# A change to a kernel

A Trainium2 kernel in Tile. Each change is traced through the code before it is run; then its result is given, and at the end why.

## The inputs

From the reference program:

~~~python
D_MODEL = 2048
BATCH = 1
SEQ = 256
DEPTH = 2
MLA_HEADS = 8
MLA_NOPE = 128
MLA_ROPE = 64
MLA_QK = MLA_NOPE + MLA_ROPE
MLA_V = 128
MLA_Q_RANK = 512
MLA_KV_RANK = 512
MLA_WIDTH = MLA_HEADS * MLA_V
ROPE_THETA = 10000.0
Q_BLOCK = 128
SGU_GROUPS = 8
SGU_CHUNK = 128
SGU_WIDTH = 1024
SGU_GROUP_DIM = SGU_WIDTH // SGU_GROUPS
GLA_HEADS = 4
GLA_DK = 128
GLA_DV = 256
GLA_GATE_RANK = 16
GLA_TAU = 16.0
GLA_CHUNK = 128
GLA_WIDTH = GLA_HEADS * GLA_DV
N_BRANCH = 3
BRANCH_WIDTH = 1024
EPS = 1e-6
IN_SIZES = (MLA_Q_RANK, MLA_KV_RANK, MLA_ROPE, MLA_WIDTH,
            SGU_WIDTH, SGU_WIDTH, SGU_WIDTH,
            GLA_HEADS * GLA_DK, GLA_HEADS * GLA_DK, GLA_WIDTH, GLA_GATE_RANK, GLA_WIDTH,
            N_BRANCH * D_MODEL)
IN_COLS = sum(IN_SIZES)
IN_SPLITS = tuple(int(c) for c in np.cumsum(IN_SIZES)[:-1])
kernel_name = "hybrid_mla_sgu_gla_gated_merge"
_drawn_inputs = setup_inputs
def setup_inputs(seed: int = 0) -> dict:
    key = jax.random.key(seed)
    ks = jax.random.split(key, 20)
    f32 = jnp.float32
    def nrm(k, shape, fan_in, mult=1.0):
        return jax.random.normal(k, shape, f32) * (fan_in ** -0.5) * mult
    def gain(k, shape):
        return 1.0 + 0.02 * jax.random.normal(k, shape, f32)
    x = jax.random.normal(ks[0], (BATCH, SEQ, D_MODEL), f32)
    offset = jax.random.randint(ks[1], (BATCH, 1), 0, SEQ, dtype=jnp.int32)
    positions = (offset + jnp.arange(SEQ, dtype=jnp.int32)[None, :]).astype(jnp.int32)
    return {
        "x": x,
        "positions": positions,
        "norm_g": gain(ks[2], (DEPTH, D_MODEL)),
        "w_in": nrm(ks[3], (DEPTH, D_MODEL, IN_COLS), D_MODEL),
        "mla_cq_norm": gain(ks[4], (DEPTH, MLA_Q_RANK)),
        "mla_ckv_norm": gain(ks[5], (DEPTH, MLA_KV_RANK)),
        "mla_w_uq": nrm(ks[6], (DEPTH, MLA_Q_RANK, MLA_HEADS * MLA_QK), MLA_Q_RANK),
        "mla_w_ukv": nrm(ks[7], (DEPTH, MLA_KV_RANK, MLA_HEADS * (MLA_NOPE + MLA_V)), MLA_KV_RANK),
        "mla_q_norm": gain(ks[8], (DEPTH, MLA_QK)),
        "mla_k_norm": gain(ks[9], (DEPTH, MLA_QK)),
        "sgu_v_norm": gain(ks[10], (DEPTH, SGU_WIDTH)),
        "sgu_w_s": nrm(ks[11], (DEPTH, SGU_GROUPS, SGU_CHUNK, SGU_CHUNK), SGU_CHUNK),
        "sgu_b_s": 1.0 + 0.02 * jax.random.normal(ks[12], (DEPTH, SGU_GROUPS, SGU_CHUNK), f32),
        "gla_w_a2": nrm(ks[13], (DEPTH, GLA_GATE_RANK, GLA_HEADS * GLA_DK), GLA_GATE_RANK),
        "gla_b_a": 0.1 * jax.random.normal(ks[14], (DEPTH, GLA_HEADS * GLA_DK), f32),
        "gla_o_norm": gain(ks[15], (DEPTH, GLA_DV)),
        "w_branch": nrm(ks[16], (DEPTH, N_BRANCH, BRANCH_WIDTH, D_MODEL), BRANCH_WIDTH),
        "w_out": nrm(ks[17], (DEPTH, D_MODEL, D_MODEL), D_MODEL, 0.5),
    }
def setup_inputs(seed=0):
    import zlib
    import numpy as np
    out = dict(_drawn_inputs(seed))
    spreads = {}
    factors = {'norm_g': 4.987,
     'mla_cq_norm': 8.0,
     'mla_ckv_norm': 8.0,
     'mla_q_norm': 8.0,
     'mla_k_norm': 8.0,
     'sgu_v_norm': 8.0,
     'sgu_b_s': 8.0,
     'gla_b_a': 5.994,
     'gla_o_norm': 8.0}
    for name, (base, spread) in spreads.items():
        noise = np.random.default_rng([zlib.crc32(name.encode()), seed]).standard_normal(out[name].shape)
        drawn = base * np.exp(spread * noise) if base else spread * noise
        out[name] = __import__('jax').numpy.asarray(drawn.astype(out[name].dtype))
    for name, factor in factors.items():
        out[name] = (out[name] * factor).astype(out[name].dtype)
    return out
~~~

## The kernel

This version passes the check below. Parts that the changes do not touch are left out, as marked.

~~~python
from contextlib import ExitStack
import numpy as np
import concourse.bass as bass
import concourse.tile as tile
from concourse import mybir
from concourse._compat import with_exitstack
F32 = mybir.dt.float32
F32R = mybir.dt.float32r
I32 = mybir.dt.int32
AF = mybir.ActivationFunctionType
ALU = mybir.AluOpType
AX = mybir.AxisListType
P = 128
D = 2048
S = 256
NT = 2
DEPTH = 2
KT = D // P
NH = 8
EPS = 1e-6
SCALE = 192.0 ** -0.5
NEG = -3.0e38
GELU_C0 = 0.7978845608028654
GELU_C1 = 0.044715
SPLIT_OFF = 6000
_COL = dict(cq=0, ckv=512, kr=1024, za=1088, u=2112, v=3136, zb=4160, qc=5184, kc=5696,
            vc=6208, ar=7232, zc=7248, gate=8272)
class Weights:
    def __init__(self, nc, tc, pools, big, small):
        self.nc, self.tc = nc, tc
        self.raw, self.hi, self.lo = pools
        self.big, self.small = big, small
        self.nb = self.ns = 0
    def chunk(self, kts, ncols):
        nc, n = self.nc, kts * ncols
        if ncols == 512:
            src = self.big[self.nb]
            self.nb += 1
        else:
            src = self.small[self.ns]
            self.ns += 1
        step = 512 if ncols == 512 and self.nb <= 2 else n
        with self.tc.high_priority(offset=SPLIT_OFF):
            raw = self.raw.tile([P, 1024], F32, tag="wraw", name="wraw")
            hi = self.hi.tile([P, 1024], F32R, tag="whi", name="whi")
            lo = self.lo.tile([P, 1024], F32R, tag="wlo", name="wlo")
# ... lines 47 to 53 left out
def trunk(ctx: ExitStack, tc: tile.TileContext, a, out, taps=None):
    nc = tc.nc
    pool = lambda name, bufs, **k: ctx.enter_context(tc.tile_pool(name=name, bufs=bufs, **k))
    const = pool("const", 1)
    wraw, whi, wlo = pool("wraw", 4), pool("whi", 3), pool("wlo", 3)
    k8, k4, k2 = pool("k8", 12), pool("k4", 8), pool("k2", 5)
    sm = pool("sm", 2)
# ... lines 61 to 63 left out
    def t8(name, dt=F32):
        return k8.tile([P, 2048], dt, tag="k8", name=name)
    def t4(name, dt=F32):
        return k4.tile([P, 1024], dt, tag="k4", name=name)
    def t2(name, dt=F32):
        return k2.tile([P, 512], dt, tag="k2", name=name)
    def ts(name, n=16, bufs=None):
        return sm.tile([P, n], F32, tag=f"s_{name}", name=name, bufs=bufs)
    def pA(name="pA"):
        return psA.tile([P, 512], F32, tag="pA", name=name)
    def pB(name="pB"):
        return psB.tile([P, 512], F32, tag="pB", name=name)
    act = nc.scalar.activation
    V = nc.vector
    def load(name, shape, dt=F32):
        t = const.tile(list(shape), dt, name=f"c_{name}")
        nc.scalar.dma_start(t, a[name])
        return t
    neghalf = const.tile([P, 16], F32, name="neghalf")
    nc.gpsimd.memset(neghalf, -0.5)
    first_in = const.tile([P, 64 + S], F32, name="first_in")
    with tc.high_priority(offset=3 * SPLIT_OFF):
        act(const.tile([P, 16], F32, name="warm"), neghalf, AF.Tanh)
        nc.scalar.dma_start(first_in, a["gx"][:, 0:64 + S])
    gains = first_in[:, 0:64].rearrange("p (l i) -> p l i", l=DEPTH)
    def gain(l, i, n=1):
        return gains[:, l, i:i + n]
    def rsqrt(ss, n, inv, name):
        m = ts(f"m_{name}")
        V.tensor_scalar(m[:, :n], ss, inv, EPS, ALU.mult, ALU.add)
        r = ts(f"r_{name}")
        nc.gpsimd.tensor_tensor(r[:, :n], m[:, :n], neghalf[:, :n], ALU.pow)
        return r[:, :n]
    tabs = const.tile([P, DEPTH, 2, 2, NT, 64], F32, name="tabs")
    def rotary_tables():
        posf = const.tile([P, NT], F32, name="posf")
        V.tensor_copy(posf, pos_i)
        ang = const.tile([P, NT, 32], F32, name="ang")
        for t in range(NT):
            V.tensor_scalar(ang[:, t, :], invf, posf[:, t:t + 1], None, ALU.mult)
        turns = const.tile([P, NT, 32], F32, name="turns")
        BIG = 12582912.0
# ... lines 106 to 108 left out
        for bits in (8, 8, 8):
            e = int(np.floor(np.log2(two_pi)))
            c = np.floor(two_pi * 2.0 ** (bits - 1 - e)) / 2.0 ** (bits - 1 - e)
            parts.append(float(c))
            two_pi -= c
        parts.append(float(np.float32(two_pi)))
        for c in parts:
            V.scalar_tensor_tensor(ang, turns, -c, ang, ALU.mult, ALU.add)
        PI_LO = 3.1415925
        V.tensor_scalar(ang, ang, PI_LO, -PI_LO, ALU.min, ALU.max)
        sin = const.tile([P, NT, 32], F32, name="sin")
        cos = const.tile([P, NT, 32], F32, name="cos")
        act(sin, ang, AF.Sin)
        act(cos, ang, AF.Sin, scale=0.5)
        V.tensor_tensor(cos, cos, cos, ALU.mult)
        V.tensor_scalar(cos, cos, -2.0, 1.0, ALU.mult, ALU.add)
        for l in range(DEPTH):
            for j in range(2):
                g = rope_g[:, l, j, :]
                b = lambda s: g[:, s:s + 32].unsqueeze(1).broadcast_to([P, NT, 32])
                V.tensor_tensor(tabs[:, l, j, 0, :, 0:32], cos, b(0), ALU.mult)
                V.tensor_tensor(tabs[:, l, j, 0, :, 32:64], cos, b(32), ALU.mult)
                V.scalar_tensor_tensor(tabs[:, l, j, 1, :, 0:32], sin, -1.0, b(32), ALU.mult, ALU.mult)
                V.tensor_tensor(tabs[:, l, j, 1, :, 32:64], sin, b(0), ALU.mult)
    W = Weights(nc, tc, (wraw, whi, wlo), a["w_big"], a["w_small"])
    work, pending = [], set()
    def step():
        while work:
            try:
                next(work[0])
                return
            except StopIteration:
                work.pop(0)
    def pause(n):
        for _ in range(n):
            yield
    def finish():
        while work:
            step()
    def block(lhs, kts, before=None):
        acc = [pA(f"acc{t}") for t in range(NT)]
        for kt in range(0, kts, 2):
# ... lines 151 to 164 left out
    def narrow_block(lhs, kts, ncols):
        acc = pA("accT")
        for kt in range(0, kts, 8):
            hs, ls = W.chunk(8, ncols)
            for k, (wh, wl) in enumerate(zip(hs, ls)):
                xh, xl, of = lhs[kt + k]
                o = acc[0:ncols, 0:S]
                nc.tensor.matmul(o, wh, xh, start=kt + k == 0, stop=False)
                nc.tensor.matmul(o, wh, xl, start=False, stop=False)
                nc.tensor.matmul(o, wl, xh, start=False, stop=kt + k == kts - 1)
                step()
        return acc
    def split(hi, lo, src, scale):
        act(hi, src, AF.Copy, scale=scale)
        V.scalar_tensor_tensor(lo, src, scale, hi.bitcast(F32), ALU.mult, ALU.subtract)
    def hl(tiles):
        v = [(t.rearrange("p (h k s) -> p h k s", h=2, k=4), id(t)) for t in tiles]
        return [(t[:, 0, k, :], t[:, 1, k, :], of) for t, of in v for k in range(4)]
    def transpose2(src, b):
        p = pB("ptr")
        for k in range(2):
            for t in range(NT):
                nc.tensor.transpose(p[:, k * S + t * P:k * S + (t + 1) * P],
                                    src[:, t, (b + k) * P:(b + k + 1) * P], ident)
        return p
    def transpose_split(src, scale, name):
        dst = t8(name, F32R)
        pending.add(id(dst))
        dv = dst.rearrange("p (h k s) -> p h (k s)", h=2, k=4)
        def steps():
            yield from pause(4)
            for kk in range(0, 4, 2):
                p = transpose2(src, kk)
                if callable(scale):
                    for k in range(2):
                        c = slice((kk + k) * S, (kk + k + 1) * S)
                        split(dv[:, 0, c], dv[:, 1, c], p[:, k * S:(k + 1) * S], scale(kk + k))
                else:
                    c = slice(kk * S, (kk + 2) * S)
                    split(dv[:, 0, c], dv[:, 1, c], p, scale)
                if kk == 2:
                    pending.discard(id(dst))
                yield
        work.append(steps())
        return dst
# ... lines 210 to 212 left out
    def first_input(j, k0, k1):
        dv = xT[j].rearrange("p (h k s) -> p h k s", h=2, k=4)
        if (j, k0) == (0, 0):
            raw = first_in[:, 64:]
        else:
            raw = t4("xTraw")
            nc.scalar.dma_start(raw[:, k0 * S:k1 * S], a["gx"][:, 64 + (4 * j + k0) * S:64 + (4 * j + k1) * S])
        for k in range(k0, k1):
            split(dv[:, 0, k, :], dv[:, 1, k, :], raw[:, k * S:(k + 1) * S], gain(0, 4 * j + k))
    with tc.high_priority(offset=2 * SPLIT_OFF):
        first_input(0, 0, 1)
    def next_input(kt):
        for at, which in ((0, (0, 1, 4)), (2, (1, 0, 4)), (6, (2, 0, 4)), (10, (3, 0, 4))):
            if kt == at:
                with tc.high_priority(offset=SPLIT_OFF):
                    first_input(*which)
    ident = load("ident", (P, P))
    mask = load("mask", (P, 256))
    tri = load("tri", (P, P))
    lvl = load("lvl", (P, 7, 64), I32)
    invf = load("invf", (P, 32))
    pos_i = load("pos", (P, NT), I32)
    rope_g = load("rope_g", (P, DEPTH, 2, 64))
    tri16 = const.tile([P, P], F32, name="tri16")
    V.tensor_scalar(tri16, tri, 1.0 / 16.0, None, ALU.mult)
    x1 = [dram.tile([S, 512], F32, name=f"x1_{nb}") for nb in range(4)]
    for l in range(DEPTH):
        lhs = hl(xT)
        first = block(lhs, KT, next_input if l == 0 else None)
        if l == 0:
            ssx = ts("ssx")
            for t in range(NT):
                x0 = t8("x0")
                nc.sync.dma_start(x0, a["x"][t * P:(t + 1) * P, :])
                for j in range(4):
                    junk = t2("junk")
                    act(junk, x0[:, j * 512:(j + 1) * 512], AF.Square, accum_out=ssx[:, t * 4 + j:t * 4 + j + 1])
        ssr = ts("ssr")
        V.tensor_reduce(ssr[:, :NT], ssx[:, 0:8].rearrange("p (t j) -> p t j", t=NT), AX.X, ALU.add)
        r = rsqrt(ssr[:, :NT], NT, 1.0 / D, "x")
        rs = ts("rs", 16)
# ... lines 254 to 263 left out
        for j in range(2):
            acc = first if j == 0 else block(lhs, KT)
            for t in range(NT):
                junk = t2("junk")
                act(junk, acc[t], AF.Square, scale=col(r, t), accum_out=ssc[:, 2 * j + t:2 * j + t + 1])
                act(cl[j][:, t, :], acc[t], AF.Copy, scale=col(r, t))
        rc = rsqrt(ssc[:, 0:4], 4, 1.0 / 512, "c")
        cT = [transpose_split(cl[j], lambda k, j=j: gain(l, 16 + 4 * j + k), f"cT{j}") for j in range(2)]
        if l == 0:
            rotary_tables()
        acc = narrow_block(lhs, KT, 80)
        kaT = t2("kaT")
        V.tensor_copy(kaT[0:80, 0:S], acc[0:80, 0:S])
        kr = ts("kr", 128, 1)
        ar = ts("ar", 32)
        sskr = ts("sskr")
        arT = sm.tile([32, S], F32, tag="arT", name="arT", bufs=1)
        V.memset(arT, 1.0)
        wa = sm.tile([17, 512], F32, tag="wa", name="wa", bufs=1)
        nc.gpsimd.dma_start(wa, a["w_a"][l])
        la = t4("la").rearrange("p (t c) -> p t c", t=NT)
        def decay():
            yield from pause(2)
            pk = pB("pk")
            for t in range(NT):
                o = pk[:, t * P:t * P + 80]
                nc.tensor.transpose(o, kaT[0:80, t * P:(t + 1) * P], ident[0:80, 0:80])
                junk = t2("junk")
                act(junk[:, 0:64], o[:, 0:64], AF.Square, scale=col(r, t), accum_out=sskr[:, t:t + 1])
                act(kr[:, t * 64:(t + 1) * 64], o[:, 0:64], AF.Copy, scale=col(r, t))
                act(ar[:, t * 16:(t + 1) * 16], o[:, 64:80], AF.Copy, scale=col(r, t))
            yield from pause(3)
            p = pB("par")
            for t in range(NT):
                nc.tensor.transpose(p[0:16, t * P:(t + 1) * P], ar[:, t * 16:(t + 1) * 16], ident)
            V.tensor_copy(arT[0:16, :], p[0:16, 0:S])
            yield from pause(3)
            for t in range(NT):
                p = pB("pz")
                nc.tensor.matmul(p, arT[0:17, t * P:(t + 1) * P], wa, start=True, stop=True)
                e = t2("e")
                act(e, p, AF.Abs)
                act(e, e, AF.Exp, scale=-1.0)
                act(e, e, AF.Ln, bias=1.0)
                V.scalar_tensor_tensor(la[:, t, :], p, 0.0, e, ALU.min, ALU.subtract)
                yield
        work.append(decay())
        def gate_silu(dst):
            for j in range(2):
                acc = block(lhs, KT)
                for t in range(NT):
                    th = t2("th")
                    act(th, acc[t], AF.Tanh, scale=col(scal["half"], t))
                    V.scalar_tensor_tensor(dst[:, t, j * 512:(j + 1) * 512], th, 1.0, acc[t],
                                           ALU.add, ALU.mult)
# ... lines 319 to 349 left out
        rqs = ts("rqs")
        V.tensor_scalar(rqs, rq, SCALE, None, ALU.mult)
        def rotate(dst, tmp, src, j, shape):
            TA, TB = tabs[:, l, j, 0], tabs[:, l, j, 1]
            bc = lambda T, s, n: T[:, :, s:s + n].unsqueeze(2).broadcast_to([P, NT, shape, n])
            V.tensor_tensor(dst, src, bc(TA, 0, 64), ALU.mult)
            V.tensor_tensor(tmp[:, :, :, 0:32], src[:, :, :, 32:64], bc(TB, 0, 32), ALU.mult)
            V.tensor_tensor(tmp[:, :, :, 32:64], src[:, :, :, 0:32], bc(TB, 32, 32), ALU.mult)
            V.tensor_tensor(dst, dst, tmp, ALU.add)
# ... lines 359 to 379 left out
        def attention():
            yield from pause(16)
            for b in range(0, NH, 2):
                act(qTn[:, b * S:(b + 2) * S], transpose2(qn, b), AF.Copy, scale=qkg)
                yield
                V.tensor_copy(kTn[:, b * S:(b + 2) * S], transpose2(kn, b))
                yield
                if b % 4 == 0:
                    act(qTr[:, b // 2 * S:(b // 2 + 2) * S], transpose2(qrr3, b // 2), AF.Copy)
                    yield
                    V.tensor_copy(kTr[:, b // 2 * S:(b // 2 + 2) * S], transpose2(krs3, b // 2))
                    yield
            def scores(i, h0):
                nk = (i + 1) * P
                p = pB("psc")
                mx = ts("mx", 4)
                out = []
                for h in (h0, h0 + 1):
                    o = p[:, (h - h0) * 256:(h - h0) * 256 + nk]
                    nc.tensor.matmul(o, qTn[:, h * S + i * P:h * S + (i + 1) * P], kTn[:, h * S:h * S + nk],
                                     start=True, stop=False)
                    rr, c = slice((h % 2) * 64, (h % 2) * 64 + 64), (h // 2) * S
                    nc.tensor.matmul(o, qTr[rr, c + i * P:c + (i + 1) * P], kTr[rr, c:c + nk],
                                     start=False, stop=True)
                    s = sm.tile([P, 256], F32, tag="s_sm", name="smx", bufs=6)
                    V.tensor_tensor_reduce(s[:, :nk], o, mask[:, 256 - nk:256], 1.0, NEG, ALU.add, ALU.max,
                                           mx[:, h - h0:h - h0 + 1])
                    out.append(s)
                    yield
                nb = ts("nbias", 4)
                V.scalar_tensor_tensor(nb[:, 0:2], mx[:, 0:2], -1.0, rqs[:, i * 8 + h0:i * 8 + h0 + 2],
                                       ALU.mult, ALU.mult)
                for h in (h0, h0 + 1):
                    s = out[h - h0]
                    act(s[:, :nk], s[:, :nk], AF.Exp, bias=nb[:, h - h0:h - h0 + 1],
                        scale=rqs[:, i * 8 + h:i * 8 + h + 1], accum_out=lsum[:, i * 8 + h:i * 8 + h + 1])
                return out
            pairs = [(i, h) for i in range(NT) for h in range(0, NH, 2)]
            yield from pause(4)
            ahead = yield from scores(*pairs[0])
            yield from pause(4)
            for n, (i, h0) in enumerate(pairs):
                sms = ahead
                if n + 1 < len(pairs):
                    ahead = yield from scores(*pairs[n + 1])
                nk, hh = (i + 1) * P, h0 // 4 * 4
                pts = []
                for s in sms:
                    pt = pB("ppt")
                    for j in range(i + 1):
                        nc.tensor.transpose(pt[:, j * P:(j + 1) * P], s[:, j * P:(j + 1) * P], ident)
                    pT = sm.tile([P, 256], F32, tag="s_pT", name="pT", bufs=3)
                    V.tensor_copy(pT[:, :nk], pt[:, :nk])
                    pts.append(pT)
                    yield
                if h0 == hh:
                    po = pB("ppv")
                for h, pT in zip((h0, h0 + 1), pts):
                    for j in range(i + 1):
                        nc.tensor.matmul(po[:, (h - hh) * P:(h - hh + 1) * P], pT[:, j * P:(j + 1) * P],
                                         vv[:, j, h * P:(h + 1) * P], start=j == 0, stop=j == i)
                    yield
                if h0 > hh:
                    rl = ts("rl", 8)
                    V.reciprocal(rl[:, 0:4], lsum[:, i * 8 + hh:i * 8 + hh + 4])
                    V.tensor_scalar(rl[:, 0:4], rl[:, 0:4], col(r, i), None, ALU.mult)
                    for h in range(hh, hh + 4):
                        c = slice(h * P, (h + 1) * P)
                        V.scalar_tensor_tensor(ya[:, i, c], po[:, (h - hh) * P:(h - hh + 1) * P],
                                               rl[:, h - hh:h - hh + 1], sza[:, i, c], ALU.mult, ALU.mult)
        work.append(attention())
        qk = t8("qk").rearrange("p (j t c) -> p j t c", j=2, t=NT)
        for j in range(2):
            acc = block(lhs, KT)
# ... lines 454 to 468 left out
        AT = t4("AT")
        ATv = AT.rearrange("p (h c s) -> p h c s", h=4, c=NT)
        V.tensor_tensor(ATv, ident.unsqueeze(1).unsqueeze(1).broadcast_to([P, 4, NT, P]),
                        dg.rearrange("p (c h) -> p h c", c=NT).unsqueeze(3).broadcast_to([P, 4, NT, P]), ALU.mult)
        bT = t4("bT")
        qkT = t8("qkT").rearrange("p (j n) -> p j n", j=2)
        S0 = t2("S0")
        yc = t8("yc").rearrange("p (t c) -> p t c", t=NT)
        def gla():
            yield from pause(4)
            for hp in range(2):
                p = pB("pb")
                for hq in range(2):
                    for c in range(NT):
                        h = hp * 2 + hq
                        nc.tensor.matmul(p[:, hq * S + c * P:hq * S + (c + 1) * P], la[:, c, h * P:(h + 1) * P],
                                         tri16, start=True, stop=True)
                act(bT[:, hp * 512:(hp + 1) * 512], p, AF.Copy)
                yield
            for j in range(2):
                for hp in range(2):
                    act(qkT[:, j, hp * 512:(hp + 1) * 512], transpose2(qk[:, j], hp * 2), AF.Copy)
                    yield
            def factors(lv):
                half = P >> lv
                X = t4("X")
                n = 1024 // (2 * half)
                v = lambda ap: ap.rearrange("p (n two j) -> p n two j", two=2, j=half)
                b4, x4 = v(bT), v(X)
                ref = b4[:, :, 0, half - 1:half].broadcast_to([P, n, half])
                V.tensor_tensor(x4[:, :, 0, :], ref, b4[:, :, 0, :], ALU.subtract)
                if lv == 0:
                    act(x4[:, :, 0, :], x4[:, :, 0, :], AF.Exp)
                    act(x4[:, :, 1, :], b4[:, :, 1, :], AF.Exp)
                else:
                    V.tensor_tensor(x4[:, :, 1, :], b4[:, :, 1, :], ref, ALU.subtract)
                    act(X, X, AF.Exp)
                V.tensor_tensor(x4[:, :, 0, :], x4[:, :, 0, :], v(qkT[:, 1])[:, :, 0, :], ALU.mult)
                V.tensor_tensor(x4[:, :, 1, :], x4[:, :, 1, :], v(qkT[:, 0])[:, :, 1, :], ALU.mult)
                return X, v
            ahead = factors(0)
            for lv in range(8):
                half = P >> lv
                X, v = ahead
                if lv < 7:
                    ahead = factors(lv + 1)
                yield from pause(8 if lv == 0 else 2)
                p = pB("plv")
                if lv == 0:
                    for h in range(4):
                        nc.tensor.matmul(p[:, h * P:(h + 1) * P], X[:, h * S:h * S + P],
                                         X[:, h * S + P:(h + 1) * S], start=True, stop=True)
                        yield
                    act(S0, p, AF.Copy)
                else:
                    for g in range(8):
                        xs = X[:, g * P:(g + 1) * P]
                        nc.tensor.matmul(p[:, g * 64:(g + 1) * 64], xs, v(xs)[:, :, 1, :], start=True, stop=True)
                        yield
                    nb = 64 // half
                    V.copy_predicated(
                        AT.rearrange("p (g b two j) -> p g b two j", g=8, two=2, j=half)[:, :, :, 1, :],
                        lvl[:, lv - 1, :].rearrange("p (b j) -> p b j", j=half).unsqueeze(1)
                        .broadcast_to([P, 8, nb, half]),
                        p.rearrange("p (g b j) -> p g b j", g=8, j=half))
            yield from pause(6)
            sso = ts("sso", 8)
            for c in range(NT):
                pos = []
                for hp in range(2):
                    p = pB("po")
                    for hq in range(2):
                        h = hp * 2 + hq
                        o = p[:, hq * 256:(hq + 1) * 256]
                        if c == 1:
                            nc.tensor.matmul(o, S0[:, h * P:(h + 1) * P], vc[:, 0, h * 256:(h + 1) * 256],
                                             start=True, stop=False)
                        nc.tensor.matmul(o, ATv[:, h, c, :], vc[:, c, h * 256:(h + 1) * 256],
                                         start=c == 0, stop=True)
                        junk = t2("junk")
                        act(junk[:, 0:256], o, AF.Square, accum_out=sso[:, c * 4 + h:c * 4 + h + 1])
                        yield
# ... lines 551 to 554 left out
                for h in range(4):
                    cc = slice(h * 256, (h + 1) * 256)
                    V.scalar_tensor_tensor(yc[:, c, cc], pos[h // 2][:, (h % 2) * 256:(h % 2 + 1) * 256],
                                           ror[:, h:h + 1], szc[:, c, cc], ALU.mult, ALU.mult)
        work.append(gla())
        og = ts("og", 2)
        V.tensor_scalar(og, gain(l, 26, 2), 0.5, None, ALU.mult)
        def gelu(dst, acc, t):
            g2 = t2("g2")
            act(g2, acc[t], AF.Square, scale=col(r, t))
            V.tensor_scalar(g2, g2, GELU_C1, 1.0, ALU.mult, ALU.add)
            V.tensor_tensor(g2, g2, acc[t], ALU.mult)
            act(g2, g2, AF.Tanh, scale=col(scal["c0"], t))
            V.scalar_tensor_tensor(dst, g2, 1.0, acc[t], ALU.add, ALU.mult)
        vg = t4("vg")
        nc.gpsimd.dma_start(vg, a["v_g"][l])
        wsT = t4("wsT")
        nc.gpsimd.dma_start(wsT, a["w_sT"][l])
        ws3 = wsT.rearrange("p (g t) -> p g t", g=8)
        V.tensor_tensor(ws3, ws3, tri.unsqueeze(1).broadcast_to([P, 8, P]), ALU.mult)
        bs = ts("bs", 8)
        nc.gpsimd.dma_start(bs, a["b_sT"][l])
        vn = t8("vn").rearrange("p (t c) -> p t c", t=NT)
        ssv = ts("ssv", 8)
        for j in range(2):
            acc = block(lhs, KT)
            for t in range(NT):
                dst = vn[:, t, j * 512:(j + 1) * 512]
                gelu(dst, acc, t)
                junk = t2("junk")
                act(junk, dst, AF.Square, scale=col(scal["half"], t), accum_out=ssv[:, t * 2 + j:t * 2 + j + 1])
        sv = ts("sv", 8)
        V.tensor_tensor(sv[:, 0:2], ssv[:, 0:4:2], ssv[:, 1:4:2], ALU.add)
        rv = rsqrt(sv[:, 0:2], 2, 1.0 / 1024, "v")
        rvh = ts("rvh", 2)
        V.tensor_tensor(rvh, rv, scal["half"], ALU.mult)
        for t in range(NT):
            V.scalar_tensor_tensor(vn[:, t, :], vn[:, t, :], rvh[:, t:t + 1], vg, ALU.mult, ALU.mult)
# ... lines 593 to 597 left out
        for j in range(2):
            acc = block(lhs, KT)
            for t in range(NT):
                th = t2("th")
                act(th, acc[t], AF.Tanh, scale=col(scal["half"], t))
                V.scalar_tensor_tensor(th, th, 1.0, acc[t], ALU.add, ALU.mult)
                d = uz[:, t, j * 512:(j + 1) * 512]
                V.scalar_tensor_tensor(d, d, col(scal["uz"], t), th, ALU.mult, ALU.mult)
        def mix():
            yield from pause(4)
            for t in range(NT):
                for gg in range(0, 8, 4):
                    p = pB("pmx")
                    for g in range(gg, gg + 4):
                        nc.tensor.matmul(p[:, (g - gg) * P:(g - gg + 1) * P], ws3[:, g, :],
                                         vn[:, t, g * P:(g + 1) * P], start=True, stop=True)
                        yield
                    for g in range(gg, gg + 4):
                        d = uz[:, t, g * P:(g + 1) * P]
                        V.scalar_tensor_tensor(d, p[:, (g - gg) * P:(g - gg + 1) * P], bs[:, g:g + 1], d,
                                               ALU.add, ALU.mult)
        finish()
        yT[2] = [transpose_split(yc[:, :, j * 512:(j + 1) * 512], lambda k: og[:, k % 2:k % 2 + 1], f"yTc{j}")
                 for j in range(2)]
        work.append(mix())
        gates = {}
        def gate_block(nb):
            for b in range(3):
                acc = block(lhs, KT)
                th = t4(f"gate{b}").rearrange("p (t c) -> p t c", t=NT)
                for t in range(NT):
                    act(th[:, t, :], acc[t], AF.Tanh, scale=col(scal["half"], t))
                gates[nb, b] = th
        mT = []
        def merge_block(nb):
            m = t4("merged").rearrange("p (t c) -> p t c", t=NT)
            for b in range(3):
                acc = block(hl(yT[b]), 8)
                g = gates.pop((nb, b))
                for t in range(NT):
                    if b == 0:
                        V.scalar_tensor_tensor(m[:, t, :], g[:, t, :], 1.0, acc[t], ALU.add, ALU.mult)
                    else:
                        V.scalar_tensor_tensor(g[:, t, :], g[:, t, :], 1.0, acc[t], ALU.add, ALU.mult)
                        V.tensor_tensor(m[:, t, :], m[:, t, :], g[:, t, :], ALU.add)
            mT.append(transpose_split(m, 0.5, f"mT{nb}"))
# ... lines 644 to 656 left out
        for nb in range(4):
# ... lines 658 to 672 left out
def _lay_out(i):
    g = {k: np.asarray(v) for k, v in i.items()}
    big, small = [], []
    def tiles(w, kts):
        k, n = w.shape
        return w.reshape(k // (kts * P), kts, P, n).transpose(0, 2, 1, 3).reshape(-1, P, kts * n)
    def put(w):
        for c in range(0, w.shape[1], 512):
            big.append(tiles(w[:, c:c + 512], 2))
    for l in range(DEPTH):
        w = g["w_in"][l]
        sec = lambda nm, n, o=0: w[:, _COL[nm] + o:_COL[nm] + o + n]
        put(sec("cq", 1024))
        small.append(tiles(np.concatenate([sec("kr", 64), sec("ar", 16)], 1), 8))
        put(sec("za", 1024))
        uq = g["mla_w_uq"][l].reshape(512, 8, 192)
        put(np.concatenate([uq[:, :, :128].reshape(512, 1024), uq[:, :, 128:].reshape(512, 512)], 1))
        ukv = g["mla_w_ukv"][l].reshape(512, 8, 2, 128)
        put(np.ascontiguousarray(ukv.transpose(0, 2, 1, 3)).reshape(512, 2048))
        for nm in ("qc", "kc"):
            put(sec(nm, 512))
        for nm in ("vc", "zc", "v", "u", "zb"):
            put(sec(nm, 1024))
        gate = lambda nb: [put(sec("gate", 512, b * D + nb * 512)) for b in range(3)]
        branch = lambda nb: [put(g["w_branch"][l, b][:, nb * 512:(nb + 1) * 512]) for b in range(3)]
        for f, nb in ((gate, 0), (gate, 1), (branch, 0), (gate, 2), (branch, 1), (gate, 3), (branch, 2), (branch, 3)):
            f(nb)
        put(g["w_out"][l])
    x = g["x"][0]
    kt = lambda v: v.reshape(-1, P).T
    gains = np.zeros((P, DEPTH, 32), np.float32)
    for l in range(DEPTH):
        gains[:, l, 0:16] = kt(g["norm_g"][l])
        gains[:, l, 16:20] = kt(g["mla_cq_norm"][l])
# ... lines 707 to 709 left out
        gains[:, l, 26:28] = kt(g["gla_o_norm"][l])
    rope_g = np.stack([np.stack([g["mla_q_norm"][l, 128:], g["mla_k_norm"][l, 128:]]) for l in range(DEPTH)])
    rep = lambda v: np.ascontiguousarray(np.broadcast_to(v, (P,) + v.shape))
    idx = np.arange(P)
    lvl = np.zeros((P, 7, 64), np.int32)
    for lv in range(1, 8):
        h = P >> lv
        q = np.arange(64) // h
        lvl[:, lv - 1, :] = (idx[:, None] // (2 * h) == q[None, :]) & (idx[:, None] % (2 * h) < h)
    mask = np.zeros((P, 256), np.float32)
    mask[:, 128:][idx[:, None] < idx[None, :]] = NEG
    return {
        "w_big": np.concatenate(big), "w_small": np.concatenate(small),
        "x": x, "gx": np.concatenate([gains.reshape(P, 64), x.T.reshape(KT, P, S).transpose(1, 0, 2).reshape(P, KT * S)], 1),
        "rope_g": rep(rope_g), "pos": np.ascontiguousarray(g["positions"].reshape(NT, P).T),
        "ident": np.eye(P, dtype=np.float32), "mask": mask,
        "tri": (idx[:, None] <= idx[None, :]).astype(np.float32), "lvl": lvl,
        "invf": rep((1.0 / (10000.0 ** (np.arange(0, 64, 2, dtype=np.float32) / np.float32(64)))).astype(np.float32)),
        "w_a": np.concatenate([g["gla_w_a2"], g["gla_b_a"][:, None, :]], 1),
        "v_g": np.stack([rep(g["sgu_v_norm"][l]) for l in range(DEPTH)]),
        "w_sT": np.ascontiguousarray(g["sgu_w_s"].transpose(0, 3, 1, 2)).reshape(DEPTH, P, 1024),
        "b_sT": np.ascontiguousarray(g["sgu_b_s"].transpose(0, 2, 1)),
    }
def build(nc, arrays):
    aps = {n: nc.dram_tensor(f"in_{n}", v.shape, mybir.dt.from_np(v.dtype), kind="ExternalInput").ap()
           for n, v in arrays.items()}
    out = nc.dram_tensor("out_0", (S, D), F32, kind="ExternalOutput").ap()
    with tile.TileContext(nc) as tc:
        trunk(tc, aps, out)
def kernel(**inputs):
    import concourse.bacc as bacc
    from concourse.bass_utils import run_bass_kernel_spmd
    arrays = _lay_out(inputs)
    nc = bacc.Bacc("TRN2", target_bir_lowering=False, num_devices=1)
    build(nc, arrays)
    r = run_bass_kernel_spmd(nc, [{f"in_{n}": v for n, v in arrays.items()}], core_ids=[0])
    return r.results[0]["out_0"].reshape(1, S, D)
~~~

## The check

Each version is built for the chip and then run in the instruction-level simulator with its race detector on. The run must end, and the outputs must be finite and agree with the reference within bounds. A version can fail by a data race, a semaphore race, a deadlock, NaN or inf, wrong values, a read of memory that it has not written, or a refusal by the build. The simulator fills memory that was never written with NaN and refuses most reads of bytes that still belong to an earlier tile. Tile gives a tile its slot at its first write; tiles of one tag take their slots in the order in which the code first writes them, while other ready work may be reordered; a deadlock over slots is found when the kernel is built.

## Change 1, to the kernel above

~~~diff
--- before.py
+++ after.py
@@ -23,6 +23,7 @@
 GELU_C0 = 0.7978845608028654
 GELU_C1 = 0.044715
 SPLIT_OFF = 6000
+_ROWS = np.concatenate([np.arange(P), np.arange(S - 1, P - 1, -1)])
 _COL = dict(cq=0, ckv=512, kr=1024, za=1088, u=2112, v=3136, zb=4160, qc=5184, kc=5696,
             vc=6208, ar=7232, zc=7248, gate=8272)
 class Weights:
@@ -122,6 +123,9 @@
         act(cos, ang, AF.Sin, scale=0.5)
         V.tensor_tensor(cos, cos, cos, ALU.mult)
         V.tensor_scalar(cos, cos, -2.0, 1.0, ALU.mult, ALU.add)
+        rg = t2("rope_g")[:, 0:256]
+        nc.scalar.dma_start(rg, a["rope_g"])
+        rope_g = rg.rearrange("p (l j d) -> p l j d", l=DEPTH, j=2)
         for l in range(DEPTH):
             for j in range(2):
                 g = rope_g[:, l, j, :]
@@ -227,14 +231,11 @@
                 with tc.high_priority(offset=SPLIT_OFF):
                     first_input(*which)
     ident = load("ident", (P, P))
-    mask = load("mask", (P, 256))
-    tri = load("tri", (P, P))
-    lvl = load("lvl", (P, 7, 64), I32)
+    mask = load("mask", (P, 384))
+    tri = load("tri", (P, NT, P))
+    lvl = load("lvl", (P, 7, P), I32)
     invf = load("invf", (P, 32))
     pos_i = load("pos", (P, NT), I32)
-    rope_g = load("rope_g", (P, DEPTH, 2, 64))
-    tri16 = const.tile([P, P], F32, name="tri16")
-    V.tensor_scalar(tri16, tri, 1.0 / 16.0, None, ALU.mult)
     x1 = [dram.tile([S, 512], F32, name=f"x1_{nb}") for nb in range(4)]
     for l in range(DEPTH):
         lhs = hl(xT)
@@ -279,7 +280,7 @@
         sskr = ts("sskr")
         arT = sm.tile([32, S], F32, tag="arT", name="arT", bufs=1)
         V.memset(arT, 1.0)
-        wa = sm.tile([17, 512], F32, tag="wa", name="wa", bufs=1)
+        wa = t2("wa")[0:17, :]
         nc.gpsimd.dma_start(wa, a["w_a"][l])
         la = t4("la").rearrange("p (t c) -> p t c", t=NT)
         def decay():
@@ -401,11 +402,13 @@
                     rr, c = slice((h % 2) * 64, (h % 2) * 64 + 64), (h // 2) * S
                     nc.tensor.matmul(o, qTr[rr, c + i * P:c + (i + 1) * P], kTr[rr, c:c + nk],
                                      start=False, stop=True)
+                    yield
+                for h in (h0, h0 + 1):
+                    o = p[:, (h - h0) * 256:(h - h0) * 256 + nk]
                     s = sm.tile([P, 256], F32, tag="s_sm", name="smx", bufs=6)
-                    V.tensor_tensor_reduce(s[:, :nk], o, mask[:, 256 - nk:256], 1.0, NEG, ALU.add, ALU.max,
+                    V.tensor_tensor_reduce(s[:, :nk], o, mask[:, i * P:i * P + nk], 1.0, NEG, ALU.add, ALU.max,
                                            mx[:, h - h0:h - h0 + 1])
                     out.append(s)
-                    yield
                 nb = ts("nbias", 4)
                 V.scalar_tensor_tensor(nb[:, 0:2], mx[:, 0:2], -1.0, rqs[:, i * 8 + h0:i * 8 + h0 + 2],
                                        ALU.mult, ALU.mult)
@@ -423,20 +426,20 @@
                 if n + 1 < len(pairs):
                     ahead = yield from scores(*pairs[n + 1])
                 nk, hh = (i + 1) * P, h0 // 4 * 4
-                pts = []
-                for s in sms:
-                    pt = pB("ppt")
+                pt = pB("ppt")
+                for k, s in enumerate(sms):
                     for j in range(i + 1):
-                        nc.tensor.transpose(pt[:, j * P:(j + 1) * P], s[:, j * P:(j + 1) * P], ident)
-                    pT = sm.tile([P, 256], F32, tag="s_pT", name="pT", bufs=3)
-                    V.tensor_copy(pT[:, :nk], pt[:, :nk])
-                    pts.append(pT)
+                        nc.tensor.transpose(pt[:, k * nk + j * P:k * nk + (j + 1) * P], s[:, j * P:(j + 1) * P], ident)
                     yield
+                pT = sm.tile([P, 512], F32, tag="s_pT", name="pT", bufs=2)
+                V.tensor_copy(pT[:, :2 * nk], pt[:, :2 * nk])
+                yield from pause(2)
                 if h0 == hh:
                     po = pB("ppv")
-                for h, pT in zip((h0, h0 + 1), pts):
+                for h in (h0, h0 + 1):
                     for j in range(i + 1):
-                        nc.tensor.matmul(po[:, (h - hh) * P:(h - hh + 1) * P], pT[:, j * P:(j + 1) * P],
+                        k = (h - h0) * nk + j * P
+                        nc.tensor.matmul(po[:, (h - hh) * P:(h - hh + 1) * P], pT[:, k:k + P],
                                          vv[:, j, h * P:(h + 1) * P], start=j == 0, stop=j == i)
                     yield
                 if h0 > hh:
@@ -482,55 +485,57 @@
                     for c in range(NT):
                         h = hp * 2 + hq
                         nc.tensor.matmul(p[:, hq * S + c * P:hq * S + (c + 1) * P], la[:, c, h * P:(h + 1) * P],
-                                         tri16, start=True, stop=True)
-                act(bT[:, hp * 512:(hp + 1) * 512], p, AF.Copy)
+                                         tri[:, c, :], start=True, stop=True)
+                act(bT[:, hp * 512:(hp + 1) * 512], p, AF.Copy, scale=1.0 / 16.0)
                 yield
             for j in range(2):
                 for hp in range(2):
                     act(qkT[:, j, hp * 512:(hp + 1) * 512], transpose2(qk[:, j], hp * 2), AF.Copy)
                     yield
+            q3, k3, b3 = (v.rearrange("p (h c s) -> p h c s", h=4, c=NT) for v in (qkT[:, 0], qkT[:, 1], bT))
             def factors(lv):
+                X = t4("X").rearrange("p (j h s) -> p j h s", j=2, h=4)
+                if lv == 0:
+                    V.tensor_tensor(X[:, 0], b3[:, :, 0, P - 1:P].broadcast_to([P, 4, P]), b3[:, :, 0, :], ALU.subtract)
+                    act(X[:, 0], X[:, 0], AF.Exp)
+                    act(X[:, 1], b3[:, :, 1, :], AF.Exp)
+                    V.tensor_tensor(X[:, 0], X[:, 0], k3[:, :, 0, :], ALU.mult)
+                    V.tensor_tensor(X[:, 1], X[:, 1], q3[:, :, 1, :], ALU.mult)
+                    return X
                 half = P >> lv
-                X = t4("X")
-                n = 1024 // (2 * half)
-                v = lambda ap: ap.rearrange("p (n two j) -> p n two j", two=2, j=half)
-                b4, x4 = v(bT), v(X)
-                ref = b4[:, :, 0, half - 1:half].broadcast_to([P, n, half])
-                V.tensor_tensor(x4[:, :, 0, :], ref, b4[:, :, 0, :], ALU.subtract)
-                if lv == 0:
-                    act(x4[:, :, 0, :], x4[:, :, 0, :], AF.Exp)
-                    act(x4[:, :, 1, :], b4[:, :, 1, :], AF.Exp)
-                else:
-                    V.tensor_tensor(x4[:, :, 1, :], b4[:, :, 1, :], ref, ALU.subtract)
-                    act(X, X, AF.Exp)
-                V.tensor_tensor(x4[:, :, 0, :], x4[:, :, 0, :], v(qkT[:, 1])[:, :, 0, :], ALU.mult)
-                V.tensor_tensor(x4[:, :, 1, :], x4[:, :, 1, :], v(qkT[:, 0])[:, :, 1, :], ALU.mult)
-                return X, v
+                v = lambda ap: ap.rearrange("p h (b two i) -> p h b two i", two=2, i=half)
+                XK, XQ = v(X[:, 0]), v(X[:, 1])
+                for c in range(NT):
+                    b5 = v(b3[:, :, c, :])
+                    at = b5[:, :, :, c, 0 if c else half - 1:1 if c else half]
+                    ref = at.broadcast_to([P, 4, P // (2 * half), half])
+                    V.tensor_tensor(XK[:, :, :, c, :], ref, b5[:, :, :, c, :], ALU.subtract)
+                    V.tensor_tensor(XQ[:, :, :, 1 - c, :], b5[:, :, :, 1 - c, :], ref, ALU.subtract)
+                act(X, X, AF.Exp)
+                for c in range(NT):
+                    V.tensor_tensor(XK[:, :, :, c, :], XK[:, :, :, c, :], v(k3[:, :, c, :])[:, :, :, c, :], ALU.mult)
+                    V.tensor_tensor(XQ[:, :, :, 1 - c, :], XQ[:, :, :, 1 - c, :], v(q3[:, :, c, :])[:, :, :, 1 - c, :],
+                                    ALU.mult)
+                return X
             ahead = factors(0)
             for lv in range(8):
-                half = P >> lv
-                X, v = ahead
+                X = ahead
                 if lv < 7:
                     ahead = factors(lv + 1)
-                yield from pause(8 if lv == 0 else 2)
+                yield from pause(8 if lv == 0 else 4)
                 p = pB("plv")
+                for h in range(4):
+                    nc.tensor.matmul(p[:, h * P:(h + 1) * P], X[:, 0, h, :], X[:, 1, h, :], start=True, stop=True)
+                    yield
                 if lv == 0:
-                    for h in range(4):
-                        nc.tensor.matmul(p[:, h * P:(h + 1) * P], X[:, h * S:h * S + P],
-                                         X[:, h * S + P:(h + 1) * S], start=True, stop=True)
-                        yield
                     act(S0, p, AF.Copy)
-                else:
-                    for g in range(8):
-                        xs = X[:, g * P:(g + 1) * P]
-                        nc.tensor.matmul(p[:, g * 64:(g + 1) * 64], xs, v(xs)[:, :, 1, :], start=True, stop=True)
-                        yield
-                    nb = 64 // half
-                    V.copy_predicated(
-                        AT.rearrange("p (g b two j) -> p g b two j", g=8, two=2, j=half)[:, :, :, 1, :],
-                        lvl[:, lv - 1, :].rearrange("p (b j) -> p b j", j=half).unsqueeze(1)
-                        .broadcast_to([P, 8, nb, half]),
-                        p.rearrange("p (g b j) -> p g b j", g=8, j=half))
+                    continue
+                half = P >> lv
+                v = lambda ap: ap.rearrange("p h (b two i) -> p h b two i", two=2, i=half)
+                m = v(lvl[:, lv - 1:lv, :].broadcast_to([P, 4, P]))
+                for c in range(NT):
+                    V.copy_predicated(v(ATv[:, :, c, :])[:, :, :, 1 - c, :], m[:, :, :, 1 - c, :],
+                                      v(p.rearrange("p (h s) -> p h s", h=4))[:, :, :, 1 - c, :])
             yield from pause(6)
             sso = ts("sso", 8)
             for c in range(NT):
@@ -568,11 +573,12 @@
             V.scalar_tensor_tensor(dst, g2, 1.0, acc[t], ALU.add, ALU.mult)
         vg = t4("vg")
         nc.gpsimd.dma_start(vg, a["v_g"][l])
-        wsT = t4("wsT")
+        wsT = t8("wsT")
         nc.gpsimd.dma_start(wsT, a["w_sT"][l])
-        ws3 = wsT.rearrange("p (g t) -> p g t", g=8)
-        V.tensor_tensor(ws3, ws3, tri.unsqueeze(1).broadcast_to([P, 8, P]), ALU.mult)
-        bs = ts("bs", 8)
+        ws3 = wsT.rearrange("p (t g s) -> p t g s", t=NT, g=8)
+        for t in range(NT):
+            V.tensor_tensor(ws3[:, t], ws3[:, t], tri[:, t:t + 1, :].broadcast_to([P, 8, P]), ALU.mult)
+        bs = ts("bs", 16)
         nc.gpsimd.dma_start(bs, a["b_sT"][l])
         vn = t8("vn").rearrange("p (t c) -> p t c", t=NT)
         ssv = ts("ssv", 8)
@@ -609,12 +615,12 @@
                 for gg in range(0, 8, 4):
                     p = pB("pmx")
                     for g in range(gg, gg + 4):
-                        nc.tensor.matmul(p[:, (g - gg) * P:(g - gg + 1) * P], ws3[:, g, :],
+                        nc.tensor.matmul(p[:, (g - gg) * P:(g - gg + 1) * P], ws3[:, t, g, :],
                                          vn[:, t, g * P:(g + 1) * P], start=True, stop=True)
                         yield
                     for g in range(gg, gg + 4):
                         d = uz[:, t, g * P:(g + 1) * P]
-                        V.scalar_tensor_tensor(d, p[:, (g - gg) * P:(g - gg + 1) * P], bs[:, g:g + 1], d,
+                        V.scalar_tensor_tensor(d, p[:, (g - gg) * P:(g - gg + 1) * P], bs[:, t * 8 + g:t * 8 + g + 1], d,
                                                ALU.add, ALU.mult)
         finish()
         yT[2] = [transpose_split(yc[:, :, j * 512:(j + 1) * 512], lambda k: og[:, k % 2:k % 2 + 1], f"yTc{j}")
@@ -698,7 +704,7 @@
         for f, nb in ((gate, 0), (gate, 1), (branch, 0), (gate, 2), (branch, 1), (gate, 3), (branch, 2), (branch, 3)):
             f(nb)
         put(g["w_out"][l])
-    x = g["x"][0]
+    x = g["x"][0][_ROWS]
     kt = lambda v: v.reshape(-1, P).T
     gains = np.zeros((P, DEPTH, 32), np.float32)
     for l in range(DEPTH):
@@ -711,24 +717,25 @@
     rope_g = np.stack([np.stack([g["mla_q_norm"][l, 128:], g["mla_k_norm"][l, 128:]]) for l in range(DEPTH)])
     rep = lambda v: np.ascontiguousarray(np.broadcast_to(v, (P,) + v.shape))
     idx = np.arange(P)
-    lvl = np.zeros((P, 7, 64), np.int32)
+    lvl = np.zeros((P, 7, P), np.int32)
     for lv in range(1, 8):
         h = P >> lv
-        q = np.arange(64) // h
-        lvl[:, lv - 1, :] = (idx[:, None] // (2 * h) == q[None, :]) & (idx[:, None] % (2 * h) < h)
-    mask = np.zeros((P, 256), np.float32)
-    mask[:, 128:][idx[:, None] < idx[None, :]] = NEG
+        lvl[:, lv - 1, :] = (idx[:, None] // (2 * h) == idx // (2 * h)) & (idx[:, None] // h != idx // h)
+    mask = np.zeros((P, 384), np.float32)
+    mask[:, 0:128][idx[:, None] < idx] = NEG
+    mask[:, 256:384][idx[:, None] > idx] = NEG
+    w_s, b_s = g["sgu_w_s"], g["sgu_b_s"]
     return {
         "w_big": np.concatenate(big), "w_small": np.concatenate(small),
         "x": x, "gx": np.concatenate([gains.reshape(P, 64), x.T.reshape(KT, P, S).transpose(1, 0, 2).reshape(P, KT * S)], 1),
-        "rope_g": rep(rope_g), "pos": np.ascontiguousarray(g["positions"].reshape(NT, P).T),
+        "rope_g": rep(rope_g.reshape(256)), "pos": np.ascontiguousarray(g["positions"][0][_ROWS].reshape(NT, P).T),
         "ident": np.eye(P, dtype=np.float32), "mask": mask,
-        "tri": (idx[:, None] <= idx[None, :]).astype(np.float32), "lvl": lvl,
+        "tri": np.stack([idx[:, None] <= idx, idx[:, None] >= idx], 1).astype(np.float32), "lvl": lvl,
         "invf": rep((1.0 / (10000.0 ** (np.arange(0, 64, 2, dtype=np.float32) / np.float32(64)))).astype(np.float32)),
         "w_a": np.concatenate([g["gla_w_a2"], g["gla_b_a"][:, None, :]], 1),
         "v_g": np.stack([rep(g["sgu_v_norm"][l]) for l in range(DEPTH)]),
-        "w_sT": np.ascontiguousarray(g["sgu_w_s"].transpose(0, 3, 1, 2)).reshape(DEPTH, P, 1024),
-        "b_sT": np.ascontiguousarray(g["sgu_b_s"].transpose(0, 2, 1)),
+        "w_sT": np.stack([w_s, w_s[:, :, ::-1, ::-1]], 1).transpose(0, 4, 1, 2, 3).reshape(DEPTH, P, 2048),
+        "b_sT": np.stack([b_s, b_s[:, :, ::-1]], 1).transpose(0, 3, 1, 2).reshape(DEPTH, P, 16),
     }
 def build(nc, arrays):
     aps = {n: nc.dram_tensor(f"in_{n}", v.shape, mybir.dt.from_np(v.dtype), kind="ExternalInput").ap()
@@ -743,4 +750,4 @@
     nc = bacc.Bacc("TRN2", target_bir_lowering=False, num_devices=1)
     build(nc, arrays)
     r = run_bass_kernel_spmd(nc, [{f"in_{n}": v for n, v in arrays.items()}], core_ids=[0])
-    return r.results[0]["out_0"].reshape(1, S, D)
+    return r.results[0]["out_0"][_ROWS].reshape(1, S, D)
~~~

### Trace

1. The hunks in order.
- `_ROWS`: rows 0..127, then 255..128.
- `rotary_tables`: `rg` is a k2 tile, 256 columns, ScalarE DMA.
- Constants: `mask` [P,384], `tri` [P,2,P], `lvl` [P,7,P]; const `rope_g` and `tri16` removed.
- `wa` moves to tag k2, rows 0:17.
- `scores`: the reduce follows both heads' matmuls; new mask slice.
- One `ppt` bank per head pair; `pT` [P,512], bufs 2; offset `k`.
- `gla`: `tri[:, c, :]`, scale 1/16 on the copy; `factors`, level matmuls and `copy_predicated` rewritten.
- `wsT` moves to k8; `bs` 16 wide; `mix` indexed by t.
- Host layouts follow the reversal; output indexed by `_ROWS`.

2. Permutation. Is `_ROWS` its own inverse? Index 128+p maps to 255-p, and index 255-p maps to 128+p. Yes, so `out_0[_ROWS]` restores the order. `x`, `gx` (from `x.T`) and `pos` all use it.

3. Mask. i=0: `mask[:, 0:128]`, NEG where p<k, causal. i=1: `mask[:, 128:384]`, 128 zero columns, then NEG where p>k. Query p is time 255-p, key k is 255-k, and the key is later when k<p. That agrees. Each head's group (start, stop) closes before the next `start=True`; by the Trainium skill, "PSUM — Partial Sum Buffer", that flag clears bits and leaves data, so the later reduce reads both heads intact.

4. `pT`. i=0: nk=128, writes 0:128 and 128:256, copy 0:256. i=1: nk=256, writes at 0, 128, 256, 384, copy 0:512, one 2 KiB bank. Matmul offsets `(h - h0) * nk + j * P` are the same numbers. Each `pT` is read by matmuls in its own trip, so two slots rotate. `s_sm`: two current plus two ahead is 4 of 6. psB holds fewer tiles than before: one `ppt` in place of two.

5. `tri`. `tri[s,0,t]` is s<=t; `tri[s,1,t]` is s>=t. In the reversed chunk, earlier times have larger indices, so the second form is the inclusive running sum. 1/16 is a power of two, so moving it is exact. SGU: `w_s[:, :, ::-1, ::-1]` stacked gives (l,t,g,q,k); the transpose (0,4,1,2,3) gives (l,k,t,g,q), matching `"p (t g s)"`. `b_sT` gives column t*8+g. `tri` is loaded before the layer loop, ahead of these reads.

6. Level 0. `X[:, 0]` = k0·exp(b0[127]-b0[s]), `X[:, 1]` = q1·exp(b1[t]), as before with q1 reversed. `S0` rows are chunk-0 keys, columns reversed queries, which fits `yc[:, 1]`.

7. Levels 1..7, values. c=0: keys in half 0, queries in half 1, `ref` at element half-1 of half 0. c=1: keys in half 1 (earlier times), `ref` at element 0 of half 1, the latest key; queries in half 0. All exponents are at most 0. Both trips of the first loop together write both halves of XK and XQ, so `act(X, X, AF.Exp)` reads only written bytes. In the product, rows in half 0 times columns in half 1 are chunk 0; rows in half 1 times columns in half 0 are chunk 1. `lvl` is 1 for the same 2h block and a different h block, which selects those. With lv=1, half=64: p=10, column 70 goes to chunk 0; p=70, column 10 goes to chunk 1. With lv=7, half=1: pairs (2b, 2b+1). The diagonal comes from `ATv` written with `ident`, which is order-free.

8. Levels 1..7, operand shapes. After slicing, the VectorE operands are [P,h,b,i], three free dims. The old `copy_predicated` operand `[:, :, :, 1, :]` was also [P,g,b,j]. Does `v` on the broadcast `lvl` split only the real dim? It keeps h (step 0) apart and splits the 128 columns; no merge is needed. One input only is in PSUM. `act(X, X, AF.Exp)` now takes [P,2,4,128], three free dims, contiguous. The matmul operands `X[:, 0, h, :]` and `X[:, 1, h, :]` are contiguous [128,128] fp32; four outputs fill one bank. Two X tiles live at once, as before.

9. `rg` in k2 (5 slots). It is written by its DMA and read only by the `tabs` writes, which need `sin`, `cos` and nothing from k2. It is released without depending on a later k2 tile. Both layers' tables are made in the one call, so dropping the const is safe. Lines 106 to 108 are left out.

10. `wa` in k2. Could five k2 tiles be held while a sixth is needed to free them? Written order: `kaT`, `wa`, then tiles from `decay` and `gate_silu`. `kaT` is freed by the two `pk` transposes, which also precede both `junk` tiles' needs. `wa` lives until the second `pz` matmul. `decay` runs: 2 pauses, then `pk` work on step 3, `par` on step 6, `pz` t=0 on step 9, t=1 on step 10. `block` is left out, so the steps per block are not printed; it consumes 16 k-tiles in 8 chunks. If the first block gives ten steps, the order is kaT, wa, junk, junk, e0, e1: e0 takes a slot at worst among five, and e1 needs one of kaT or the junks, all freed earlier. The second `pz` matmul does not depend on e1. With fewer steps, `th` tiles come between, each freed by its own VectorE op on `acc`. No printed line forms a cycle.

11. `wsT` in k8 (12 slots). It is written before the v blocks and held through `mix`. Printed k8 tiles live around then: xT 4 (16 k-tiles, 4 each), `qkT`, `yc`, `vn`, `wsT`, which is 8; `qk` until its transposes; `uz`, `szc`, `vc`, `sza`/`ya` are sliced over 2×1024 columns, but their allocations are left out. At `mix`, after `finish()`: xT 4, `vn`, `uz`, `wsT`, `yc`, two `yTc`, and branch a as up to 2 to 3 tiles. That is 12 to 13, but `yc` is freed by its transposes once both `yTc` tiles have slots. The count cannot be closed from the printed lines. The VectorE mask on `ws3` waits for the slot through the DMA; a cycle there needs unseen lifetimes. k4 loses one tenant.

12. Space per partition. Added: mask 512 B, tri 512 B, lvl 1792 B, `pT` 4096-3072 = 1024 B, `bs` 64 B: 3904 B. Removed: rope_g 1024, tri16 512, wa 2048: 3584 B. Net growth is about 320 B. Printed pools: 40+96+32+10 = 178 KiB plus const and sm; the total cannot be formed because tiles are left out.

13. Weighing. The reversal is carried consistently through mask, `tri`, `lvl`, SGU weights, positions and output, and every new read has a writer. The riskiest new access is `copy_predicated` from the merged product, closed by `(idx[:, None] // h != idx // h)` with the `1 - c` column slice. The open risks are a k8 slot deadlock from `wsT`, then a space or operand refusal; none follows from printed lines. The version should pass.

Verdict before the run: it passes the check (chance of passing: 70 in 100).

### Result

The version failed with a data race.

~~~text
PsumBankConflict: PSUM bank conflict (core 0): PE WRITE(psc_1554) and the earlier PE WRITE(psc_1554) both use PSUM bank 4, partitions 0-31, and nothing orders them: the earlier instruction is PE instruction #771 and engine PE is only synchronized with PE instructions through #733. PSUM collision: two Tensor Engine matmuls from different row tiles (stationary operands at SBUF partitions 0 and 64, tiling mode 64x128) write the same PSUM bank quadrant (partitions 0-127 and 0-127) without ordering. The PE array runs different row tiles of one tiling mode concurrently; on trn2 this is NRT error 1004 (PSUM_COLLISION) at 4 or more fp32 columns per matmul and silently wrong sums at 1-2 columns.
Prior Instruction I-1557 :  PE Matmult out=[dt.float32@psc_1554_set:[[512, 128], [1, 128]]] in=[dt.float32@kTr_1319_set:[[1024, 64], [1, 128]], dt.float32@qTr_1318_set:[[1024, 64], [1, 128]]] start_tensor_calc=False stop_tensor_calc=True tile_size=(64, 128) tile_position=(0, 0) 
Current Instruction I-1562 :  PE Matmult out=[dt.float32@psc_1554_set+256:[[512, 128], [1, 128]]] in=[dt.float32@kTr_1319_set+65536:[[1024, 64], [1, 128]], dt.float32@qTr_1318_set+65536:[[1024, 64], [1, 128]]] start_tensor_calc=False stop_tensor_calc=True tile_size=(64, 128) tile_position=(64, 0)  update:S[PE_49]+=10
~~~

## Trying a fix

Both writers are the rope matmuls of one `psc` tile, bank 4, with i=0 (128 columns). I-1557, instruction #771, reads `qTr` and `kTr` rows 0:64 for the even head; I-1562 reads rows 64:128 (+65536) for the odd head and writes at column 256. `rr` puts them on row tiles (0, 0) and (64, 0). Disjoint columns do not help, and queue order does not order row tiles. Before, the even head's `tensor_tensor_reduce` stood between: it waited for that head's matmuls, and the odd head's first matmul waited for its read of the bank. The added `yield` and second `for h in (h0, h0 + 1):` moved it behind both heads. A repair needs a semaphore-ordered access between the heads; the reduce gives it without another bank. The `ppt`, `ppv` and `plv` operands span all 128 rows, so none repeats the slip.

~~~diff
--- before.py
+++ after.py
@@ -403,11 +403,9 @@
                     nc.tensor.matmul(o, qTr[rr, c + i * P:c + (i + 1) * P], kTr[rr, c:c + nk],
                                      start=False, stop=True)
-                    yield
-                for h in (h0, h0 + 1):
-                    o = p[:, (h - h0) * 256:(h - h0) * 256 + nk]
                     s = sm.tile([P, 256], F32, tag="s_sm", name="smx", bufs=6)
                     V.tensor_tensor_reduce(s[:, :nk], o, mask[:, i * P:i * P + nk], 1.0, NEG, ALU.add, ALU.max,
                                            mx[:, h - h0:h - h0 + 1])
                     out.append(s)
+                    yield
                 nb = ts("nbias", 4)
                 V.scalar_tensor_tensor(nb[:, 0:2], mx[:, 0:2], -1.0, rqs[:, i * 8 + h0:i * 8 + h0 + 2],
~~~

Each head's reduce again stands between the two row tiles, so the odd head's matmuls start only after the even head's have completed. Two yields per call remain, no tile is added, and the new `mask` slice, the shared `ppt` and the wide `pT` stay. The build had already found slots and space; the small reordering should not alter that. The remaining risk is a fault in the rewritten `gla` or the `mix` path, which the stopped run may have hidden, though their arithmetic agrees with the reversal. Chance of passing: 88 in 100.

The patched version passed the check.

The run confirms the cure: with the reduce between the heads, the check, race detector included, passes; the patched version was not run on a chip. The patch gives up issuing both heads' matmuls before the first reduce. "A repair needs a semaphore-ordered access between the heads" is too strong: `rr` depends on `h % 2`, so two heads of one parity in a bank would share a row tile and need no such access. "Each head's reduce again stands between the two row tiles" is also inexact: only the even head's reduce stands between them, and the odd head's follows both.

## Why change 1 failed

The rule comes from the Trainium skill, "PSUM — Partial Sum Buffer": different row tiles may not write one bank at once, and software must order them. Before the change, the VectorE read between the heads did that, because Tile orders two engines on one bank.

That page measures status 1004 when such writes overlap. It also says that matmuls start and complete in program order, which the message does not accept as ordering. A 128-row `qTn` matmul stands between the two; the chip case was not run.

The trace in hindsight. Step 1 recorded "the reduce follows both heads' matmuls". Step 3 then closed it with "that flag clears bits and leaves data, so the later reduce reads both heads intact". That is true of the written-bits, but it tested only the data. It never asked which wait left with the moved VectorE read, nor which partitions `rr` gives the two heads that share `p`. The page cited in step 3 carries the row-tile warning.

Step 13 therefore named the wrong riskiest access: the patched version passed with the `copy_predicated` from the merged product unchanged. The k8 deadlock and the space refusal of steps 11 and 12 did not occur, since the failing version already built and ran; the sums of step 12 recount correctly. Step 10 says that both `pk` transposes precede both `junk` tiles' needs; in the code the second transpose comes after the first `junk` is written, which did no harm here.

To carry over. When a VectorE or ScalarE read or write of a PSUM bank is moved out from between matmuls, list the start partitions of the stationary operands of all matmuls that write that bank. If two of one tiling mode lie in different row tiles, the moved access may have been the only thing ordering them.
